# A change to a kernel

A Trainium2 kernel in Tile. Each change is traced through the code before it is run; then its result is given, and at the end why.

## The inputs

From the reference program:

~~~python
D_MODEL = 2048
BATCH = 1
SEQ = 256
DEPTH = 2
GRID_W = 64
MIX_WIDTH = D_MODEL
HALF = MIX_WIDTH // 2
HEAD_DIM = 128
NA_HEADS = HALF // HEAD_DIM
NA_WIN_ROWS_MAX = 8
NA_WIN_COLS = 16
HG_HEADS = HALF // HEAD_DIM
HG_EXPAND = 128
HG_FDIM = HG_HEADS * HG_EXPAND
HG_VDIM = HALF // HG_HEADS
HG_CHUNK = 64
POOL_WINDOWS = (2, 4, 8, 16)
POOL_GROUPS = len(POOL_WINDOWS)
POOL_GROUP_DIM = HALF // POOL_GROUPS
GQA_Q_HEADS = HALF // HEAD_DIM
GQA_KV_HEADS = 2
KV_W = GQA_KV_HEADS * HEAD_DIM
Q_BLOCK = 128
ROPE_THETA = 10000.0
FFN_HIDDEN = -(-8 * D_MODEL // (3 * 256)) * 256
AB_IN = 3 * HALF + 2 * HG_FDIM + HG_FDIM + 2 * HALF
CD_IN = HALF + HALF + 2 * KV_W
N_AB = (DEPTH + 1) // 2
N_CD = DEPTH // 2
DN_ALPHA = (2 * DEPTH) ** 0.25
DN_BETA = (8 * DEPTH) ** -0.25
LN_EPS = 1e-5
RMS_EPS = 1e-6
kernel_name = "hybrid_natten_hgrn2_pool_gqa_encoder"
_drawn_inputs = setup_inputs
def setup_inputs(seed: int = 0) -> dict:
    key = jax.random.key(seed)
    ks = jax.random.split(key, 19)
    n = jax.random.normal
    f32 = jnp.float32
    return {
        "x": n(ks[0], (BATCH, SEQ, D_MODEL), f32),
        "ab_w_in": n(ks[1], (N_AB, D_MODEL, AB_IN), f32) * D_MODEL ** -0.5,
        "ab_w_out": n(ks[2], (N_AB, MIX_WIDTH, D_MODEL), f32) * (MIX_WIDTH ** -0.5 * DN_BETA),
        "na_rpb": 0.1 * n(ks[3], (N_AB, NA_HEADS, 2 * NA_WIN_ROWS_MAX - 1, 2 * NA_WIN_COLS - 1), f32),
        "hg_lb_logits": 0.5 * n(ks[4], (N_AB, HG_FDIM), f32),
        "hg_norm_w": 1.0 + 0.1 * n(ks[5], (N_AB, HALF), f32),
        "cd_w_in": n(ks[6], (N_CD, D_MODEL, CD_IN), f32) * D_MODEL ** -0.5,
        "cd_w_out": n(ks[7], (N_CD, MIX_WIDTH, D_MODEL), f32) * (MIX_WIDTH ** -0.5 * DN_BETA),
        "pool_w": n(ks[8], (N_CD, POOL_GROUPS, POOL_GROUP_DIM, POOL_GROUP_DIM), f32) * POOL_GROUP_DIM ** -0.5,
        "pool_scale": 1.0 + 0.1 * n(ks[9], (N_CD, HALF), f32),
        "d_q_norm": 1.0 + 0.1 * n(ks[10], (N_CD, HEAD_DIM), f32),
        "d_k_norm": 1.0 + 0.1 * n(ks[11], (N_CD, HEAD_DIM), f32),
        "ln_mix_g": 1.0 + 0.1 * n(ks[12], (DEPTH, D_MODEL), f32),
        "ln_mix_b": 0.02 * n(ks[13], (DEPTH, D_MODEL), f32),
        "ffn_w_gate": n(ks[14], (DEPTH, D_MODEL, FFN_HIDDEN), f32) * D_MODEL ** -0.5,
        "ffn_w_up": n(ks[15], (DEPTH, D_MODEL, FFN_HIDDEN), f32) * D_MODEL ** -0.5,
        "ffn_w_down": n(ks[16], (DEPTH, FFN_HIDDEN, D_MODEL), f32) * (FFN_HIDDEN ** -0.5 * DN_BETA),
        "ln_ffn_g": 1.0 + 0.1 * n(ks[17], (DEPTH, D_MODEL), f32),
        "ln_ffn_b": 0.02 * n(ks[18], (DEPTH, D_MODEL), f32),
    }
def setup_inputs(seed=0):
    import zlib
    import numpy as np
    out = dict(_drawn_inputs(seed))
    spreads = {}
    factors = {'na_rpb': 8.0, 'hg_norm_w': 3.546, 'd_q_norm': 8.0, 'd_k_norm': 8.0, 'pool_scale': 2.727}
    for name, (base, spread) in spreads.items():
        noise = np.random.default_rng([zlib.crc32(name.encode()), seed]).standard_normal(out[name].shape)
        drawn = base * np.exp(spread * noise) if base else spread * noise
        out[name] = __import__('jax').numpy.asarray(drawn.astype(out[name].dtype))
    for name, factor in factors.items():
        out[name] = (out[name] * factor).astype(out[name].dtype)
    return out
~~~

## The kernel

This version passes the check below. Parts that the changes do not touch are left out, as marked.

~~~python
import math
from contextlib import ExitStack
import numpy as np
import concourse.bass as bass
import concourse.tile as tile
from concourse import mybir
from concourse._compat import with_exitstack
from concourse.masks import make_identity
F32 = mybir.dt.float32
F32R = mybir.dt.float32r
I32 = mybir.dt.int32
AF = mybir.ActivationFunctionType
ALU = mybir.AluOpType
PSUM = bass.MemoryType.PSUM
P = 128
T = 256
NT = T // P
D = 2048
KT = D // P
NCH = 512
HEADS = 8
HID = 5632
NHC = HID // NCH
# ... lines 24 to 28 left out
ALPHA = 4.0 ** 0.25
# ... lines 30 to 33 left out
A_Q, A_K, A_V, H_Q, H_FF, H_FB, H_I, H_G = (8 * i for i in range(8))
def ab_plan():
    def chunk(kind, i):
        if kind in ("g", "v"):
            return [(H_G if kind == "g" else A_V) + 4 * i + a for a in range(4)]
        first, second = {"hgz": (H_FF, H_FB), "hgq": (H_Q, H_I), "qk": (A_Q, A_K)}[kind]
        return [first + 2 * i, first + 2 * i + 1, second + 2 * i, second + 2 * i + 1]
    return [((kind, i), chunk(kind, i)) for kind, i in AB_ORDER]
def cd_plan():
    return [
        ("kv", list(range(16, 20))),
        (("q", 0), list(range(8, 12))),
        (("q", 1), list(range(12, 16))),
        (("c", 0), list(range(0, 4))),
        (("c", 1), list(range(4, 8))),
    ]
AB_ORDER = (('hgz', 0), ('hgq', 0), ('hgz', 1), ('hgq', 1), ('g', 0), ('v', 0), ('qk', 0), ('qk', 1), ('hgz', 2), ('hgq', 2), ('hgz', 3), ('hgq', 3), ('v', 1), ('qk', 2), ('qk', 3), ('g', 1))
AB_OUT_GROUPS = (2, 0, 1, 3)
CD_OUT_GROUPS = (2, 0, 3, 1)
# ... lines 53 to 62 stand in the diff
    mult, add, sub = ALU.mult, ALU.add, ALU.subtract
    cp = ctx.enter_context(tc.tile_pool(name="cp", bufs=1))
    wp = ctx.enter_context(tc.tile_pool(name="wp", bufs=1))
    ap_ = ctx.enter_context(tc.tile_pool(name="acts", bufs=1))
    sm = ctx.enter_context(tc.tile_pool(name="sm", bufs=4))
    banks = {}
    def open_banks(kind):
        if banks:
# ... lines 71 to 90 stand in the diff
        return nc.tensor.transpose(o, src, eye)
    def split(hi, lo, src):
        nc.scalar.copy(hi, src)
        return nc.vector.tensor_tensor(lo, src, hi.bitcast(F32), op=sub).ins
    pending = []
    rings = [(wp, 4)]
    turn = [0]
    def open_ring(pool, bufs):
        rings.append((pool, bufs))
        turn[0] = -12
    ahead = []
    held = [0]
    last_load = [None]
    low = []
    first = [True]
    idle_work = []
    def load_half(src, between=()):
        behind = ahead if held[0] > 0 else ()
        held[0] -= 1
        slots = [r for r in rings for _ in range(r[1])]
        pool, bufs = rings[0] if turn[0] < 0 else slots[turn[0] * 3 % len(slots) if len(slots) % 3 else turn[0] % len(slots)]
        turn[0] += 1
        with tc.high_priority(offset=400):
            raw = wp.tile([P, 2, NCH], F32, tag="raw", name="raw", bufs=4)
            hi = pool.tile([P, 2, NCH], F32R, tag="whi", name="whi", bufs=bufs)
            lo = pool.tile([P, 2, NCH], F32R, tag="wlo", name="wlo", bufs=bufs)
            parts = 1 + len(between)
            n = 2 // parts
            for i in range(parts):
                if i:
                    between[i - 1]()
                s = slice(i * n, (i + 1) * n)
                load = nc.sync.dma_start(raw[:, s, :], src[:, s, :])
                if first[0]:
                    tc.keep_in_program_order(load)
                last_load[0] = load.ins
                with ExitStack() as order:
                    for ins in behind:
                        order.enter_context(tc.issue_after(ins))
                    low.append(split(hi[:, s, :], lo[:, s, :], raw[:, s, :]))
        return hi, lo
    def two(k):
        return k, k + 1
    later = []
    def half_done(n=1):
        for entry in list(later):
            entry[0] -= n
            if entry[0] <= 0:
                later.remove(entry)
                entry[1]()
    def mm_chunk(halves, lhs, outs, tok_major=False, after=None, before=None):
        n = len(halves)
        loaded = []
        def step():
            if next(pending[0], None) is None:
                pending.pop()
        def mms(i, tok, pin=False, kks=(0, 1)):
# ... lines 148 to 158 stand in the diff
            for tok in range(NT):
                for i in range(n):
                    if pending and i >= FIRST_STEP:
                        step()
                    mms(i, tok, True)
                    if pending and tok == 0:
                        held[0] = HELD
                while pending:
                    step()
# ... lines 168 to 174 stand in the diff
                        for work in idle_work[:2]:
                            work()
                    del idle_work[:2]
                for kks in ((0,), (1,)) if before and i == 0 else ((0, 1),):
                    for tok in range(NT):
                        mms(i, tok, kks=kks)
                half_done()
            if after:
                for tok in range(NT):
                    after(tok)
    def rstd_of(var, n, scale=None, eps=LN_EPS):
        r = sm.tile([P, 8], F32, tag="rstd", name="rstd", bufs=6)
        if scale is None:
            nc.vector.tensor_scalar(r[:, :n], var, eps, None, op0=add)
        else:
            nc.vector.tensor_scalar(r[:, :n], var, scale, eps, op0=mult, op1=add)
        nc.gpsimd.tensor_tensor(r[:, :n], r[:, :n], mhalf[:, :n], op=ALU.pow)
        return r
    def new_xT():
        xh = [ap_.tile([P, KT, P], F32R, tag=f"xTh{t}", name=f"xTh{t}") for t in range(NT)]
        xl = [ap_.tile([P, KT, P], F32R, tag=f"xTl{t}", name=f"xTl{t}") for t in range(NT)]
        return xh, xl
    def new_yT():
        yh = ap_.tile([P, 4, T], F32R, tag="yTh", name="yTh", bufs=4)
        yl = ap_.tile([P, 4, T], F32R, tag="yTl", name="yTl", bufs=4)
        return yh, yl
    def x_lhs(xT):
        return lambda tok, k: (xT[0][tok][:, k, :], xT[1][tok][:, k, :])
    def y_lhs(groups):
        def f(tok, k):
            g = groups[k // 4]
            s = slice(tok * P, (tok + 1) * P)
            return g[0][:, k % 4, s], g[1][:, k % 4, s]
        return f
    def transpose4(src, hi, lo, ahead_by=0):
        t = trp()
        for k in range(4):
            transpose(t[:, k * P : (k + 1) * P], src[:, k * P : (k + 1) * P], ident)
        v = t.rearrange("p (k t) -> p k t", k=4)
        with tc.high_priority(offset=ahead_by):
            return split(hi, lo, v)
    def split_tile(pool, shape, src, tag, bufs=1):
        hi = pool.tile(shape, F32R, tag=tag + "h", name=tag + "h", bufs=bufs)
        lo = pool.tile(shape, F32R, tag=tag + "l", name=tag + "l", bufs=bufs)
# ... lines 219 to 227 stand in the diff
        return pair[0][ix], pair[1][ix]
    def new_stats():
        return [sm.tile([P, 4, 6], F32, tag=f"st{t}", name=f"st{t}", bufs=1) for t in range(NT)]
    def residual_tools(res, gam, bet, betT, stats, defer=False):
        def evac(tok, n, psum, start, last):
            r = res[tok][:, n * NCH : (n + 1) * NCH]
            if start:
                nc.vector.scalar_tensor_tensor(r, r, ALPHA, psum, op0=mult, op1=add)
            else:
                nc.vector.tensor_tensor(r, r, psum, op=add)
            if last:
                nc.vector.bn_stats(stats[tok][:, n, :], r)
        def norm(tok, xT=None, out_rows=None):
            mv = sm.tile([P, 2], F32, tag="mv", name="mv", bufs=2)
            nc.vector.bn_aggr(mv, stats[tok])
            rstd = rstd_of(mv[:, 1:2], 1)
            def cols(j):
                s = slice(j * NCH, (j + 1) * NCH)
                return res[tok][:, s], gam[:, s], bet[:, s]
            def centre(j):
                r, g, _ = cols(j)
                return nc.vector.scalar_tensor_tensor(r, r, mv[:, 0:1], g, op0=sub, op1=mult)
            def scale(j):
                r, _, b = cols(j)
                return nc.vector.scalar_tensor_tensor(r, r, rstd[:, 0:1], b, op0=mult, op1=add)
            def store(j):
                nc.sync.dma_start(out_rows[tok * P : (tok + 1) * P, j * NCH : (j + 1) * NCH], cols(j)[0])
            if out_rows is None:
                for j in range(4):
                    dve = centre(j)
                for j in range(4):
                    r = cols(j)[0]
                    act = nc.scalar.activation(r, r, AF.Copy, scale=rstd[:, 0:1])
                ahead[:] = [dve.ins, act.ins]
                pending.append(flip(tok, xT))
            else:
                for j in (3, 0, 1):
                    tc.keep_in_program_order(centre(j))
                r, _, b = cols(3)
                nc.scalar.activation(r, r, AF.Copy, scale=rstd[:, 0:1])
                nc.gpsimd.tensor_tensor(r, r, b, op=add)
                for j in (0, 1, 2):
                    if j == 2:
                        tc.keep_in_program_order(centre(j))
                    tc.keep_in_program_order(scale(j))
                    store(j)
                store(3)
        def flip(tok, xT):
            for j in range(4):
                s = slice(j * NCH, (j + 1) * NCH)
                r = res[tok][:, s]
                with tc.high_priority(offset=1000):
                    t = mxp() if j % 2 else trp()
                    for k in range(4):
                        tc.keep_in_program_order(transpose(t[:, k * P : (k + 1) * P], r[:, k * P : (k + 1) * P], ident))
                    for part in range(2):
                        for k in range(4):
                            hi, lo = xT[0][tok][:, 4 * j + k, :], xT[1][tok][:, 4 * j + k, :]
                            tk, bk = t[:, k * P : (k + 1) * P], betT[:, 4 * j + k : 4 * j + k + 1]
                            if part == 0:
                                act = nc.scalar.activation(hi, tk, AF.Identity, bias=bk)
                            else:
                                dve = nc.vector.scalar_tensor_tensor(lo, tk, bk, hi.bitcast(F32), op0=add, op1=sub)
                if defer:
                    idle_work.append(lambda r=r, s=s: nc.vector.tensor_tensor(r, r, bet[:, s], op=add))
                else:
                    nc.gpsimd.tensor_tensor(r, r, bet[:, s], op=add)
                if j == 3:
                    ahead[:] = [dve.ins, act.ins]
                yield j
        return evac, norm
    def load_gb(pool, i, which):
        g = pool.tile([P, D], F32, tag="gam", name="gam", bufs=1)
        b = pool.tile([P, D], F32, tag="bet", name="bet", bufs=1)
        nc.sync.dma_start(g, a[f"ln_{which}_g"][i : i + 1, :].to_broadcast([P, D]))
        nc.sync.dma_start(b, a[f"ln_{which}_b"][i : i + 1, :].to_broadcast([P, D]))
        bT = pool.tile([P, 64], F32, tag="betT", name="betT", bufs=1)[:, :KT]
        nc.sync.dma_start(bT, a[f"ln_{which}_bT"][i])
        return g, b, bT
    def out_proj(w, order, groups, res, gb):
        evac, norm = residual_tools(res, *gb, new_stats(), True)
        lhs = y_lhs(groups)
        xT = new_xT()
        for n in range(4):
            outs = [acc() for _ in range(NT)]
            halves = [(w[n, 2 * g + i], two(4 * g + 2 * i)) for g in order for i in range(2)]
            def after(tok):
                with tc.high_priority(offset=1000 if n == 3 else 0):
                    evac(tok, n, outs[tok], True, True)
                    if n == 3:
                        norm(tok, xT)
            mm_chunk(halves, lhs, outs, tok_major=(n == 3), after=after)
# ... lines 320 to 326 stand in the diff
            s = slice(2 * SEVEN[0], 2 * SEVEN[0] + 2 * n)
            nc.vector.tensor_tensor(xs[:, t], xT[0][t][:, s, :].bitcast(F32), xT[1][t][:, s, :].bitcast(F32), op=add)
            yield
        x11, x12, x21, x22 = (xs[:, t, e : 2 * n : 2, :] for t in range(2) for e in range(2))
        e, f, g, h = (fs[:, i] for i in range(4))
        nc.vector.tensor_tensor(e, x22, x21, op=sub)
        nc.vector.tensor_tensor(f, e, x11, op=add)
        yield
        nc.vector.tensor_tensor(g, x11, x21, op=sub)
        nc.vector.tensor_tensor(h, x12, f, op=sub)
        yield
        hi, lo = split_tile(sp, [P, 4, n, P], fs, "fm")
        for i, p in enumerate(SEVEN):
# ... lines 340 to 408 stand in the diff
        def whole(c, first):
            gouts = [acc() for _ in range(NT)]
            sil = {}
            def silu(tok):
                if sps:
                    sil[tok] = sps[0].tile([P, NCH], F32, tag=f"g{tok}", name=f"g{tok}", bufs=1)
                else:
                    sil[tok] = mix_pool.tile([P, NCH], F32, tag="sil", name="sil", bufs=3)
                nc.scalar.activation(sil[tok], gouts[tok], AF.Silu)
            mm_chunk([(w[c, i][:, :2], (2 * i, 2 * i + 1)) for i in range(8)], lhs, gouts, tok_major=first, after=silu)
            uouts = [mxp() for _ in range(NT)]
            y = new_yT()
            def gated(tok):
# ... lines 422 to 432 stand in the diff
                    if next(making[0], "end") == "end":
                        return
            later.append([1, make])
        def change_rooms():
            close_mix()
# ... lines 438 to 486 stand in the diff
        for p in probs:
            t = trp().rearrange("p (k q) -> p k q", k=NT)
            for kt in range(NT):
                for qt in range(NT):
                    transpose(t[:, kt, qt * P : (qt + 1) * P], p[:, qt, kt * P : (kt + 1) * P], ident)
            pts.append(split_tile(pool, [P, NT, T], t, "pt", 2))
        o = mxp().rearrange("p (h q) -> p h q", h=2)
        for h, pt in enumerate(pts):
            for kt in range(NT):
                mm3(o[:, h, :], v_of(h, kt), at(pt, slice(None), kt), kt == 0, kt == NT - 1)
        return o
    def exp_rows(pool, src, nm):
        e = pool.tile([P, NT, T], F32, tag="e", name="e", bufs=2)
        z = sm.tile([P, NT], F32, tag="z", name="z")
        for qt in range(NT):
            nc.scalar.activation(e[:, qt, :], src[:, qt, :], AF.Exp, bias=nm[:, qt : qt + 1], accum_out=z[:, qt : qt + 1])
        rz = sm.tile([P, NT], F32, tag="rz", name="rz")
        nc.vector.reciprocal(rz, z)
        for qt in range(NT):
            nc.vector.tensor_scalar(e[:, qt, :], e[:, qt, :], rz[:, qt : qt + 1], None, op0=mult)
        return e
    def ab_mixer(mp, xT, yT):
        x0s = [None]
        def load_x(i):
# ... lines 511 to 515 left out
            s = slice(2 * i, 2 * i + n)
            r = slice(2 * i % 4, 2 * i % 4 + n)
            x0 = x0s[0]
            def part(tok):
                with tc.high_priority(offset=400):
                    tc.keep_in_program_order(nc.sync.dma_start(x0[:, tok, r], a["xT"][tok, :, s, :]))
                    split(xT[0][tok][:, s, :], xT[1][tok][:, s, :], x0[:, tok, r])
# ... lines 523 to 530 left out
        lg, ex, rs, lbp, lb, om = (sm.tile([P, HEADS], F32, name=n, bufs=1) for n in ("lg", "ex", "rs", "lbp", "lb", "om"))
        def constants_in():
            first[0] = False
            with tc.issue_after(last_load[0]):
# ... lines 535 to 538 left out
            nc.vector.tensor_tensor(ex, lg, lg, op=sub)
            nc.scalar.activation(ex, ex, AF.Exp)
            nc.vector.reciprocal(rs, ex)
            nc.vector.tensor_tensor(lbp, ex, rs, op=mult)
            nc.vector.tensor_tensor(lb, lbp, lbp, op=sub)
            nc.vector.tensor_scalar(om, lb, -1.0, 1.0, op0=mult, op1=add)
        lhs = x_lhs(xT)
        obn, hg, vn = {}, {}, {}
        def pair(tag, bufs=2):
            return mp.tile([P, 2, T], F32, tag=tag, name=tag, bufs=bufs)
        def nat(outs, scale=None):
            t = mp.tile([P, NT, NCH], F32, tag="nat", name="nat", bufs=2)
            for tok in range(NT):
                if scale is None:
                    nc.scalar.copy(t[:, tok, :], outs[tok])
                else:
                    nc.scalar.activation(t[:, tok, :256], outs[tok][:, :256], AF.Copy, scale=scale)
                    nc.scalar.copy(t[:, tok, 256:], outs[tok][:, 256:])
# ... lines 557 to 565 left out
        def hgz(i, outs):
            t = nat(outs)
            st = {}
            for d, col in (("f", 0), ("b", 256)):
# ... lines 570 to 573 left out
                nc.scalar.activation(k, z, AF.Sigmoid, scale=-1.0)
                for h in range(2):
                    c = 2 * i + h
                    nc.vector.tensor_scalar(f[:, h, :], sg[:, h, :], om[:, c : c + 1], lb[:, c : c + 1], op0=mult, op1=add)
                    nc.vector.tensor_scalar(k[:, h, :], k[:, h, :], om[:, c : c + 1], None, op0=mult)
                st["P" + d], st["k" + d] = f, k
            hg[i] = st
        def hgq(i, outs):
            st = hg.pop(i)
# ... lines 583 to 585 left out
            for tok in range(NT):
                nc.scalar.copy(t[:, tok, :], outs[tok][:, :256])
                nc.scalar.copy(v[:, tok, :], outs[tok][:, 256:])
# ... lines 589 to 592 left out
            nc.vector.tensor_tensor(q, z, sg, op=mult)
# ... lines 594 to 597 left out
            def scores(kk, qq, cross):
                m = mxp().rearrange("p (g t) -> p g t", g=4)
                for h in range(2):
                    for s in range(NT):
                        r = 1 - s if cross else s
                        nc.tensor.matmul(
                            m[:, 2 * h + s, :],
                            kk[:, h, s * P : (s + 1) * P],
# ... lines 606 to 612 left out
            for l, m in enumerate(LEVELS + (P,)):
                def cut(x, which):
                    return x.rearrange("p h (b w m) -> p (h b) w m", w=2, m=m)[:, :, which, :]
                qq, kk = pair("qq"), pair("kk")
                nc.vector.tensor_tensor(cut(qq, 1), cut(q, 1), cut(Pf, 1), op=mult)
                nc.vector.tensor_tensor(cut(qq, 0), cut(q, 0), cut(Pb, 0), op=mult)
                nc.vector.tensor_tensor(cut(kk, 0), cut(kf, 0), cut(Qf, 0), op=mult)
                nc.vector.tensor_tensor(cut(kk, 1), cut(kb, 1), cut(Qb, 1), op=mult)
                r = scores(kk, qq, m == P)
                if l == 0:
                    nc.scalar.copy(att[:, 0], r)
                elif m == P:
                    nc.scalar.copy(att[:, 1], r)
                else:
                    nc.vector.copy_predicated(att[:, 0], mask(l), r)
                if m < P:
# ... lines 629 to 631 left out
                    nc.vector.tensor_tensor(cut(Qf, 0), cut(Qf, 0), total(Pf, 1, m - 1), op=mult)
                    nc.vector.tensor_tensor(cut(Qb, 1), cut(Qb, 1), total(Pb, 0, 0), op=mult)
                    nc.vector.tensor_tensor(cut(Pf, 1), cut(Pf, 1), total(Pf, 0, m - 1), op=mult)
                    nc.vector.tensor_tensor(cut(Pb, 0), cut(Pb, 0), total(Pb, 1, 0), op=mult)
            kk = pair("kk")
# ... lines 637 to 684 left out
        def natten(i, outs):
# ... lines 686 to 700 left out
            for h in range(2):
# ... lines 702 to 707 left out
                for qt in range(NT):
                    nc.vector.tensor_tensor_reduce(
# ... lines 710 to 712 left out
                        scale=1.0,
# ... lines 714 to 726 left out
        for c, ((kind, i), _) in enumerate(ab_plan()):
            outs = [acc() for _ in range(NT)]
# ... lines 729 to 732 left out
    def cd_constants(pool):
        cc = pool.tile([P, NT, P], F32, name="cc", bufs=1)
        sn = pool.tile([P, NT, P], F32, name="sn", bufs=1)
        nc.sync.dma_start(cc, a["rope_cos"])
        nc.sync.dma_start(sn, a["rope_sin"])
        nw = {}
        for n in ("q", "k"):
            nw[n] = pool.tile([P, P], F32, name=f"nw{n}", bufs=1)
            nc.sync.dma_start(nw[n], a[f"d_{n}_norm"][0:1, :].to_broadcast([P, P]))
        nc.vector.tensor_scalar(nw["q"], nw["q"], QSCALE, None, op0=mult)
        pscale = pool.tile([P, 64], F32, name="pscale", bufs=1)[:, :8]
        nc.sync.dma_start(pscale, a["pool_scale"])
        rcount = pool.tile([P, 4, 2, EDGE], F32, name="rcount", bufs=1)
        nc.sync.dma_start(rcount, a["rcount"])
        band = pool.tile([P, 4, NT, T], F32R, name="band", bufs=1)
        for g in range(0, 4, 2):
            s = slice(g, g + 2)
            raw = wp.tile([P, 2, NT, T], F32, tag="raw", name="braw", bufs=4)
            nc.sync.dma_start(raw, a["band"][:, s])
            nc.scalar.copy(band[:, s], raw)
        return cc, sn, nw, pscale, rcount, band
    def cd_mixer(mp, consts, xT, yT):
        cc, sn, nw, pscale, rcount, band = consts
        lhs = x_lhs(xT)
# ... lines 757 to 811 left out
        def pool(j, outs):
# ... lines 813 to 815 left out
            for gg in range(2):
# ... lines 817 to 842 left out
                for dt in range(2):
                    k = 2 * gg + dt
                    sc = pscale[:, 2 * g + dt : 2 * g + dt + 1]
                    hi, lo = yT[j][0][:, k, :], yT[j][1][:, k, :]
                    nc.scalar.activation(hi, y_ps[:, dt, :], AF.Identity, scale=sc)
                    nc.vector.scalar_tensor_tensor(lo, y_ps[:, dt, :], sc, hi.bitcast(F32), op0=mult, op1=sub)
        waiting = []
        for c, (kind, _) in enumerate(cd_plan()):
            outs = [acc() for _ in range(NT)]
# ... lines 852 to 854 left out
            elif kind[0] == "q":
                for work in waiting:
# ... lines 857 to 860 left out
            else:
                pool(kind[1], outs)
                while waiting:
                    waiting.pop()()
    xT = new_xT()
    yT = [new_yT() for _ in range(4)]
    with tc.tile_pool(name="wab", bufs=1) as wab:
        rings.append((wab, 2))
        with tc.tile_pool(name="ab", bufs=1) as mp:
            ab_mixer(mp, xT, yT)
    rings.pop()
    rp = ctx.enter_context(tc.tile_pool(name="res", bufs=1))
    res = [rp.tile([P, D], F32, name=f"res{t}") for t in range(NT)]
    for tok in range(NT):
        nc.sync.dma_start(res[tok], a["x"][tok * P : (tok + 1) * P, :])
    def later_pool(stack, name):
        return stack.enter_context(tc.tile_pool(name=name, bufs=1, reuse_waits="tile"))
    kept = ExitStack()
    def keep(name):
        return later_pool(kept, name)
    def layer_end(i, w, groups, yT, last):
        stack = ExitStack()
        open_ring(later_pool(stack, f"fr{i}"), 7 - 4 * i)
        fp = later_pool(stack, f"f{i}")
        def close():
            del rings[1:]
            stack.close()
            kept.close()
        xT = out_proj(w, groups, yT, res, load_gb(fp, i, "mix"))
        return ffn(i, xT, res, fp, close, keep, last)
    consts = []
    xT = layer_end(0, a["ab_out"], AB_OUT_GROUPS, yT, False)
    yT = [new_yT() for _ in range(4)]
    with tc.tile_pool(name="cd", bufs=1, reuse_waits="tile") as mp:
# ... lines 895 to 897 left out
def constants():
# ... lines 899 to 908 left out
    for g, w in enumerate(POOL_WINDOWS):
        lo, hi = np.clip(pos - w // 2, 0, T), np.clip(pos + w // 2, 0, T)
# ... lines 911 to 942 left out
def pairs(gate, up):
# ... lines 944 to 993 left out
~~~

## The check

Each version is built for the chip and then run in the instruction-level simulator with its race detector on. The run must end, and the outputs must be finite and agree with the reference within bounds. A version can fail by a data race, a semaphore race, a deadlock, NaN or inf, wrong values, a read of memory that it has not written, or a refusal by the build. The simulator fills memory that was never written with NaN and refuses most reads of bytes that still belong to an earlier tile. Tile gives a tile its slot at its first write; tiles of one tag take their slots in the order in which the code first writes them, while other ready work may be reordered; a deadlock over slots is found when the kernel is built.

## Change 1, to the kernel above

~~~diff
--- before.py
+++ after.py
@@ -53,10 +53,11 @@
 FIRST_STEP = 5
 HELD = 6
 FREE = 7
-PHASES = ((0, 1, 2), (3, 4, 5, 6), (7, 8, 9, 10))
-SEVEN = (5, 6, 7)
-PAIRS = (0, 1, 5, 2, 6, 3, 7, 4)
-BEHIND = (10, 4, 0)
+ROUNDS = (((2, 3), (0, 1)), ((4, 5), (2, 3)), ((6, 7), (4, 5)), ((8, 9), (6, 7)), ((10,), (8,)))
+LAST = (9, 10)
+SEVEN = (4, 5, 6, 7)
+PLAIN = (0, 1, 2, 3)
+GAPS = (2, 1, 1, 2)
 @with_exitstack
 def trunk(ctx: ExitStack, tc: tile.TileContext, a, out):
     nc = tc.nc
@@ -71,20 +72,18 @@
             banks["stack"].close()
         stack = ctx.enter_context(ExitStack())
         pool = stack.enter_context(tc.tile_pool(name="ps", bufs=1, space=PSUM, reuse_waits="tile"))
-        banks.update(stack=stack, pool=pool, kind=kind, side=0)
+        banks.update(stack=stack, pool=pool, kind=kind)
     def bank(tag, bufs):
         return banks["pool"].tile([P, NCH], F32, tag=tag, name=tag, bufs=bufs)
-    def side_bank(other=False):
-        return bank("ab"[banks["side"] ^ other] + "side", 4)
     open_banks("uses")
     mhalf = cp.tile([P, 32], F32, name="mhalf")[:, :8]
     nc.gpsimd.memset(mhalf, -0.5)
     ident = cp.tile([P, P], F32, name="ident")
     make_identity(nc, ident)
     def acc():
-        return bank("acc", 3) if banks["kind"] == "uses" else side_bank()
+        return bank("acc", 3 if banks["kind"] == "uses" else 4)
     def trp():
-        return bank("tr", 2) if banks["kind"] == "uses" else side_bank(True)
+        return bank("tr", 2) if banks["kind"] == "uses" else bank("un", 4)
     def mxp():
         return bank("mx", 3)
     def transpose(o, src, eye):
@@ -148,11 +147,15 @@
             hi, lo = loaded[i]
             for kk in kks:
                 xh, xl = lhs(tok, halves[i][1][kk])
-                first = i == 0 and kk == 0
-                last = i == n - 1 and kk == 1
-                mm3(outs[tok], (xh, xl), (hi[:, kk, :], lo[:, kk, :]), first, last, pin)
+                to = halves[i][2] if len(halves[i]) > 2 else 0
+                same = [j for j in range(n) if len(halves[j]) < 3 or halves[j][2] == to]
+                first = i == same[0] and kk == 0
+                last = i == same[-1] and kk == 1
+                o = outs[tok][to] if len(halves[i]) > 2 else outs[tok]
+                mm3(o, (xh, xl), (hi[:, kk, :], lo[:, kk, :]), first, last, pin)
         if tok_major:
-            for i, (src, _) in enumerate(halves):
+            for i, half in enumerate(halves):
+                src = half[0]
                 if pending and i >= FREE:
                     held[0] = 1
                 loaded.append(load_half(src))
@@ -168,7 +171,8 @@
                 if after:
                     after(tok)
         else:
-            for i, (src, _) in enumerate(halves):
+            for i, half in enumerate(halves):
+                src = half[0]
                 loaded.append(load_half(src, before(i) if before else ()))
                 if i >= n // 2:
                     with tc.issue_after(low[-1]):
@@ -219,9 +223,9 @@
         if src is not None:
             split(hi, lo, src)
         return hi, lo
-    def mm3(o, lhs, rhs, start, stop, pin=False):
+    def mm3(o, lhs, rhs, start, stop, pin=False, **more):
         for n, (a, b) in enumerate(((1, 0), (0, 0), (0, 1))):
-            ins = nc.tensor.matmul(o, lhs[a], rhs[b], start=start and n == 0, stop=stop and n == 2)
+            ins = nc.tensor.matmul(o, lhs[a], rhs[b], start=start and n == 0, stop=stop and n == 2, **more)
             if pin:
                 tc.keep_in_program_order(ins)
     def at(pair, *ix):
@@ -320,7 +324,7 @@
         return xT
     def forms_of(sp, xT, out):
         n = len(SEVEN)
-        xs = sp.tile([P, NT, 2 * n, P], F32, tag="rs", name="xs", bufs=1)
+        xs = sp.tile([P, NT, 2 * n, P], F32, tag="rs", name="xs", bufs=2)
         fs = sp.tile([P, 4, n, P], F32, tag="z", name="fs", bufs=1)
         yield
         for t in range(NT):
@@ -340,69 +344,97 @@
             x = lambda t, k: (xT[0][t][:, k, :], xT[1][t][:, k, :])
             e, f, g, h = (at((hi, lo), slice(None), j, i) for j in range(4))
             out[p] = {"11": x(0, 2 * p), "12": x(0, 2 * p + 1), "22": x(1, 2 * p + 1), "e": e, "f": f, "g": g, "h": h}
-    def load_seven(sp, src, behind, split_behind):
-        with ExitStack() as order:
-            order.enter_context(tc.high_priority(offset=400))
-            if behind:
-                order.enter_context(tc.issue_after(behind))
-            raw = sp.tile([P, 4, NCH], F32, tag="rs", name="rs", bufs=1)
-            hi = sp.tile([P, 7, NCH], F32R, tag="sh", name="sh", bufs=2)
-            lo = sp.tile([P, 7, NCH], F32R, tag="sl", name="sl", bufs=2)
+    def load_seven(sp, src):
+        with tc.high_priority(offset=400):
+            raw = sp.tile([P, 4, NCH], F32, tag="rs", name="rs", bufs=2)
+            hi = sp.tile([P, 4, NCH], F32R, tag="sh", name="sh", bufs=2)
+            lo = sp.tile([P, 4, NCH], F32R, tag="sl", name="sl", bufs=2)
+            zh = sp.tile([P, NCH], F32R, tag="zh", name="zh", bufs=4)
+            zl = sp.tile([P, NCH], F32R, tag="zl", name="zl", bufs=4)
             z = sp.tile([P, 4, NCH], F32, tag="z", name="z", bufs=1)
             last_load[0] = nc.sync.dma_start(raw, src).ins
-            if split_behind:
-                order.enter_context(tc.issue_after(split_behind))
-            nc.scalar.copy(hi[:, :3], raw[:, :3])
+            nc.scalar.copy(hi[:, 0], raw[:, 0])
             nc.vector.tensor_tensor(z[:, :2], raw[:, 0:3:2], raw[:, 3:4].to_broadcast([P, 2, NCH]), op=add)
             nc.vector.tensor_tensor(z[:, 2], z[:, 0], raw[:, 2], op=add)
             nc.vector.tensor_tensor(z[:, 3], z[:, 2], raw[:, 1], op=add)
-            nc.vector.tensor_tensor(lo[:, :3], raw[:, :3], hi[:, :3].bitcast(F32), op=sub)
-            split(hi[:, 3:], lo[:, 3:], z)
-        return lambda i: (hi[:, i, :], lo[:, i, :])
-    SEVEN_ORDER = ((0, "11", "p1"), (5, "f", "p6"), (3, "e", "p5"), (4, "g", "p7"), (1, "12", "c11"), (2, "h", "c12"), (6, "22", "c21"))
-    def unit(sp, pairs, sevens, w, lhs, forms, yT, opening, read=None):
-        b = {n: side_bank() for n in ("c11", "c21", "c12", "c22")}
-        begun = set()
-        left = {n: 4 * (len(pairs) - len(sevens)) // 2 for n in b}
-        for _, _, n in SEVEN_ORDER:
-            left[n] = left.get(n, 0) + len(sevens)
+            nc.vector.tensor_tensor(lo[:, 0], raw[:, 0], hi[:, 0].bitcast(F32), op=sub)
+            split(hi[:, 1:], lo[:, 1:], z[:, :3])
+            split(zh, zl, z[:, 3])
+        return lambda i: (hi[:, i, :], lo[:, i, :]), (zh, zl)
+    BEGIN = ((0, "11", "c11"), (3, "f", "c12"), (1, "e", "c22"), (2, "g", "c21"))
+    def unit(sp, w, lhs, forms, y, down, flips):
+        def run(n):
+            for _ in range(n):
+                next(down, None)
+        run(2)
+        while flips:
+            flips.pop(0)()
+        b = {n: bank("un", 4) for n in ("c11", "c12", "c22", "c21")}
+        edge = {}
+        for i, (p, gap) in enumerate(zip(SEVEN, GAPS)):
+            wt, edge[p] = load_seven(sp, w[p])
+            for j, x, name in BEGIN:
+                mm3(b[name], forms[p][x], wt(j), i == 0, i == len(SEVEN) - 1)
+            if i == len(SEVEN) - 1:
+                with tc.high_priority(offset=1000):
+                    g0, g1 = (sp.tile([P, NCH], F32, tag=n, name=n, bufs=1) for n in ("g0", "g1"))
+                    nc.scalar.copy(g0, b["c11"])
+                    nc.vector.tensor_tensor(g1, b["c12"], g0, op=sub)
+                    nc.vector.tensor_tensor(b["c12"], g1, b["c22"], op=sub)
+                    nc.vector.tensor_tensor(g1, g1, b["c21"], op=sub)
+                    nc.scalar.activation(b["c21"], g1, AF.Copy, scale=-1.0)
+                    nc.vector.tensor_tensor(b["c22"], g1, b["c22"], op=sub)
+            run(gap)
+        left = {n: 4 * len(PLAIN) // 2 + (n != "c22") * len(SEVEN) for n in b}
         def product(name, x, wt):
             left[name] -= 1
-            mm3(b[name], x, wt, name not in begun, left[name] == 0)
-            begun.add(name)
-        behind = [low[-n] if opening and n else None for n in BEHIND]
-        for p in pairs:
-            if p in sevens:
-                if "p1" not in b:
-                    b.update((n, side_bank(True)) for n in ("p1", "p6", "p5", "p7"))
-                wt = load_seven(sp, w[p], behind.pop(0), read[-1] if read and p != sevens[0] else None)
-                for i, x, name in SEVEN_ORDER:
-                    product(name, forms[p][x], wt(i))
-            else:
-                for n, ks in ((0, (2 * p, 2 * p + 1)), (1, (2 * p + 1, 2 * p))):
-                    hi, lo = load_half(w[p][:, 2 * n : 2 * n + 2])
+            mm3(b[name], x, wt, False, left[name] == 0, skip_group_check=True)
+        for p, s in zip(PLAIN, SEVEN):
+            hi, lo = load_half(w[s][:, 1:3])
+            for i, x, name in ((0, "12", "c11"), (1, "h", "c12")):
+                product(name, forms[s][x], (hi[:, i, :], lo[:, i, :]))
+            product("c21", forms[s]["22"], edge[s])
+            half_done()
+            for n, ks in ((0, (2 * p, 2 * p + 1)), (1, (2 * p + 1, 2 * p))):
+                hi, lo = load_half(w[p][:, 2 * n : 2 * n + 2])
+                for tok in range(NT):
+                    for kk in range(2):
+                        product(f"c{tok + 1}{n + 1}", lhs(tok, ks[kk]), (hi[:, kk, :], lo[:, kk, :]))
+                half_done()
+        with tc.high_priority(offset=1000):
+            for tok in range(NT):
+                g = sp.tile([P, NCH], F32, tag=f"g{tok}", name=f"g{tok}", bufs=1)
+                nc.scalar.activation(g, b[f"c{tok + 1}1"], AF.Silu)
+                nc.vector.tensor_tensor(g, g, b[f"c{tok + 1}2"], op=mult)
+                s = slice(tok * P, (tok + 1) * P)
+                flips.append(lambda g=g, s=s: transpose4(g, y[0][:, :, s], y[1][:, :, s], 1000))
+    def down_steps(w, chunks, ys, res, start):
+        lhs = y_lhs(ys)
+        for n in range(4):
+            outs = [acc() for _ in range(NT)]
+            r = [res[tok][:, n * NCH : (n + 1) * NCH] for tok in range(NT)]
+            fresh = start and n < 2
+            if not fresh:
+                with tc.high_priority(offset=400):
                     for tok in range(NT):
-                        for kk in range(2):
-                            product(f"c{tok + 1}{n + 1}", lhs(tok, ks[kk]), (hi[:, kk, :], lo[:, kk, :]))
-                    half_done()
-        with tc.high_priority(offset=1000):
-            g0, w_, v, x = (sp.tile([P, NCH], F32, tag=n, name=n, bufs=1) for n in ("g0", "g1", "u0", "u1"))
-            nc.scalar.copy(g0, b["p1"])
-            nc.vector.tensor_tensor(w_, g0, b["p6"], op=sub)
-            nc.vector.tensor_tensor(v, w_, b["p5"], op=add)
-            nc.vector.tensor_tensor(w_, w_, b["p7"], op=add)
-            nc.vector.tensor_tensor(x, w_, b["p5"], op=add)
-            nc.vector.tensor_tensor(g0, g0, b["c11"], op=add)
-            nc.scalar.activation(g0, g0, AF.Silu)
-            nc.vector.tensor_tensor(v, b["c12"], v, op=sub)
-            nc.vector.tensor_tensor(w_, w_, b["c21"], op=add)
-            nc.scalar.activation(w_, w_, AF.Silu)
-            nc.vector.tensor_tensor(x, b["c22"], x, op=sub)
-            banks["side"] ^= 1
-            for tok, (g, u) in enumerate(((g0, v), (w_, x))):
-                nc.vector.tensor_tensor(g, g, u, op=mult)
-                s = slice(tok * P, (tok + 1) * P)
-                later.append([2 + tok, lambda g=g, s=s: transpose4(g, yT[0][:, :, s], yT[1][:, :, s], 1000)])
+                        nc.scalar.activation(outs[tok], r[tok], AF.Copy, scale=ALPHA if start else 1.0)
+            steps = [(c, ci, i) for ci, c in enumerate(chunks) for i in range(2)]
+            for c, ci, i in steps:
+                hi, lo = load_half(w[n, 2 * c + i])
+                for tok in range(NT):
+                    for kk in range(2):
+                        begin = (c, i, kk) == (chunks[0], 0, 0)
+                        end = (c, i, kk) == (chunks[-1], 1, 1)
+                        x = lhs(tok, 4 * ci + 2 * i + kk)
+                        mm3(outs[tok], x, (hi[:, kk, :], lo[:, kk, :]), fresh and begin, end, skip_group_check=not fresh)
+                half_done()
+                if (c, i) == (chunks[-1], 1):
+                    for tok in range(NT):
+                        if fresh:
+                            nc.vector.scalar_tensor_tensor(r[tok], r[tok], ALPHA, outs[tok], op0=mult, op1=add)
+                        else:
+                            nc.scalar.copy(r[tok], outs[tok])
+                yield
     def ffn(layer, xT, res, mix_pool, close_mix, keep, last):
         lhs = x_lhs(xT)
         w = a[f"gu{layer}"]
@@ -422,11 +454,15 @@
                 with tc.high_priority(offset=1000):
                     nc.vector.tensor_tensor(sil[tok], sil[tok], uouts[tok], op=mult)
                 s = slice(tok * P, (tok + 1) * P)
-                later.append([(4 if first else 2) + tok, lambda: read.append(transpose4(sil[tok], y[0][:, :, s], y[1][:, :, s], 0 if first else 1000))])
+                work = lambda: transpose4(sil[tok], y[0][:, :, s], y[1][:, :, s], 0 if first else 1000)
+                if first:
+                    later.append([4 + tok, work])
+                else:
+                    flips.append(work)
             mm_chunk([(w[c, i][:, 2:], (2 * i + 1, 2 * i)) for i in range(8)], lhs, uouts, after=gated)
             return y
         stack = ExitStack()
-        forms, making, sps, read = {}, [], [], []
+        forms, making, sps, flips = {}, [], [], []
         def make():
             with tc.issue_after(low[-1]):
                 for _ in range(2):
@@ -438,49 +474,53 @@
             sps.append(later_pool(stack, f"sp{layer}"))
             making.append(forms_of(sps[0], xT, forms))
             later.append([1, make])
-        nxt = cdp = None
-        groups = {}
-        for pi, chunks in enumerate(PHASES):
-            end = pi == len(PHASES) - 1
-            for c in chunks:
-                if c < 2:
-                    groups[c] = whole(c, c == 0)
-                    if c == 0:
-                        later.append([6, change_rooms])
-                    else:
-                        open_banks("sides")
-                else:
-                    groups[c] = new_yT()
-                    unit(sps[0], PAIRS, SEVEN, w[c], lhs, forms, groups[c], pi and c == chunks[0], read if pi == 0 else None)
-            gl = [groups[c] for c in chunks]
-            if end:
-                stack.close()
-                open_banks("uses")
-                cdp = None if last else keep("cdc")
-                open_ring(keep(f"er{layer}"), 4)
-                open_ring(later_pool(stack, f"e{layer}"), 3)
-                fp = later_pool(stack, f"g{layer}")
-                nxt = None if last else new_xT()
-            stats = new_stats()
-            evac, norm = residual_tools(res, None, None, None, stats)
-            for n in range(4):
-                if cdp and n == 1:
-                    consts.extend(cd_constants(cdp))
-                if end and n == 1:
-                    evac, norm = residual_tools(res, *load_gb(fp, layer, "ffn"), stats)
-                outs = [acc() for _ in range(NT)]
-                halves = [(a[f"down{layer}"][n, 2 * c + i], two(4 * ci + 2 * i)) for ci, c in enumerate(chunks) for i in range(2)]
-                def after(tok):
-                    with tc.high_priority(offset=1000 if end and n == 3 else 0):
-                        evac(tok, n, outs[tok], pi == 0, end)
-                        if end and n == 3:
-                            norm(tok, nxt, out if last else None)
-                mm_chunk(halves, y_lhs(gl), outs, tok_major=(end and n == 3), after=after)
-            if not end:
-                banks["side"] ^= 1
-        if end:
-            rings.pop()
-            stack.close()
+        groups = {c: None for c in range(2)}
+        groups[0] = whole(0, True)
+        later.append([6, change_rooms])
+        groups[1] = whole(1, False)
+        open_banks("units")
+        wd = a[f"down{layer}"]
+        for units, chunks in ROUNDS:
+            down = down_steps(wd, chunks, [groups[c] for c in chunks], res, chunks[0] == 0)
+            for c in units:
+                groups[c] = new_yT()
+                unit(sps[0], w[c], lhs, forms, groups[c], down, flips)
+        stack.close()
+        open_banks("uses")
+        cdp = None if last else keep("cdc")
+        open_ring(keep(f"er{layer}"), 4)
+        open_ring(later_pool(stack, f"e{layer}"), 3)
+        fp = later_pool(stack, f"g{layer}")
+        nxt = None if last else new_xT()
+        stats = new_stats()
+        evac, norm = residual_tools(res, None, None, None, stats)
+        yl = y_lhs([groups[c] for c in LAST])
+        def some(ns, order):
+            return [(wd[n, 2 * LAST[ci] + i], two(4 * ci + 2 * i), j) for ci, j, n in order for i in range(2)]
+        def both(tok):
+            for j in range(2):
+                evac(tok, j, outs[tok][j], False, True)
+        outs = [[acc(), None] for _ in range(NT)]
+        for tok in range(NT):
+            outs[tok][1] = mxp()
+        def before(i):
+            if i == 2:
+                while flips:
+                    flips.pop(0)()
+            return ()
+        mm_chunk(some((0, 1), [(ci, j, j) for ci in range(2) for j in range(2)]), yl, outs, after=both, before=before)
+        if cdp:
+            consts.extend(cd_constants(cdp))
+        evac, norm = residual_tools(res, *load_gb(fp, layer, "ffn"), stats)
+        ends = [[acc(), mxp()] for _ in range(NT)]
+        def after(tok):
+            with tc.high_priority(offset=1000):
+                for j in range(2):
+                    evac(tok, 2 + j, ends[tok][j], False, True)
+                norm(tok, nxt, out if last else None)
+        mm_chunk(some((2, 3), [(ci, j, 2 + j) for j in range(2) for ci in range(2)]), yl, ends, tok_major=True, after=after)
+        rings.pop()
+        stack.close()
         return nxt
     def attend(pool, probs, v_of):
         pts = []
~~~

### Trace

1. Hunks in order.
 - Constants: `PHASES` becomes `ROUNDS` and `LAST`; `SEVEN` has four entries, `PLAIN` four, `GAPS` sums to 6.
 - Banks: kind "units" has tags `acc` 4 and `un` 4.
 - `mm_chunk`: a half may carry a third item that selects one of two output banks.
 - `mm3` forwards keywords.
 - `forms_of`, `load_seven`: `rs` bufs 2, `sh`/`sl` shrink, new tags `zh`/`zl` bufs 4.
 - `unit`: products in two stages, with VectorE/ScalarE rewriting the banks in between; `down_steps` interleaved.
 - `whole`: transposes of chunk 1 go to `flips`.
 - `ffn`: rounds, then two final `mm_chunk` calls with 8 halves each.

2. Is the algebra intact? `wt(0..3)` are raw0, z0, z1, z2, and `edge` is z3. With raw = W11, W21, W22, W12, the first stage leaves c11=p1, c12=p6, c22=p5, c21=p7. Then g1=p6-p1, c12=p6-p1-p5, g1=p6-p1-p7, c21=-g1, c22=p6-p1-p7-p5. The old end had c12-(p1-p6+p5), (p1-p6+p7)+c21 and c22-(p1-p6+p7+p5), so the signs agree. `load_half(w[s][:, 1:3])` brings W21 and W22 for "12" and "h". `left` is 8 for c22 and 12 for the others; the four `PLAIN` trips give 8 to each bank, the seven part 4 to three of them. Values close.

3. Do the rewritten banks accumulate? The four BEGIN banks are written over 512 columns with start at i == 0, and the Trainium skill's PSUM page states that VectorE and ScalarE writes leave the written bits as they are. The bits stay set, so later start=False products add. Each VectorE instruction there has one PSUM input.

4. `down_steps` seeds by ScalarE unless `start and n < 2`. Those two fresh trips use four `acc` tiles, and `acc` has four bufs, so each bank gets a full start matmul if slots rotate. The slot choice is not printed, and this stays a small open risk.

5. Are all steps of `down` taken? Two chunks give 4 × 4 = 16 steps, and two units give 2 × (2 + 6) = 16. The last round has 8 steps and one unit, 8. Does a step read a y before its transposes? In unit 2, `run(2)` reads chunk 0 only, then `flips` writes chunk 1. In unit 4 it reads chunk 2, flipped in unit 3. In the first final call `before(2)` flips chunk 10, first read at i = 4. Closed.

6. Space of `sp`, bytes per partition. Before: rs 8192, sh+sl 57344, z 8192, fm 12288, four [P, 512] tiles 8192; 94208 in all. After: rs 16384, sh+sl 32768, zh+zl 16384, z 8192, fm 16384, g0+g1 4096; 94208 again. No growth.

7. PSUM tags at the end: `outs` takes two `acc` and two `mx` of three. `ends[1][1]` is first written at i = 4 of tok 1, and the flip of `norm` takes its `mx` from i = 5 (`FIRST_STEP`). The first-write order fits the slots.

8. Weight slots in the final part. `open_ring` runs twice and each sets `turn[0] = -12`. The rings are then (wp, 4), (er, 4), (e, 3), 11 slots. `pool, bufs = rings[0] if turn[0] < 0 else slots[...]`. The first final `mm_chunk` has 2 × 2 × 2 = 8 halves, turns -12 to -5, all in wp. It is not tok_major, so each half is used by both toks at once and freed: it runs.

9. The second call, `tok_major=True`, starts at turn -4. Halves 0 to 3 have turns -4, -3, -2, -1: wp, four tiles. Half 4 has turn 0: index 0*3 % 11 = 0, wp. Half 5 has turn 1: index 3, wp. Half 6: index 6, er. Half 7: index 9, e. So six halves go to wp, whose `whi` and `wlo` have bufs 4.

10. Can half 4 take the slot of half 0? In the tok_major branch the loads are all entered first, then `for tok in range(NT): for i in range(n): ... mms(i, tok, True)`. Half 0 is read by tok 0 at i = 0 and again by tok 1 at i = 0, so its slot is free only after tok 1's matmul. Tok 0 at i = 4 reads half 4. `pin=True` calls `tc.keep_in_program_order(ins)` on each matmul, which puts tok 0, i = 4 before tok 1, i = 0. Half 4 waits for the slot of half 0, that waits for tok 1's matmul, which waits behind tok 0's matmul on half 4. This is a cycle.

11. Does something move `turn` in between? `cd_constants` and `load_gb` use direct DMAs and their own tiles, not `load_half`. `turn` changes only in `load_half` and `open_ring`, as far as printed. The `flips` are transposes and take no weight slot.

12. Did the earlier version escape for a countable reason? It ran n = 0, 1, 2 first with 24 halves, so its tok_major chunk started at turn 12: indices 3, 6, 9, 1, 4, 7, 10, 2, with three in wp, three in er, two in e. All eight fitted. The change cut the halves before it from 24 to 8, while the -12 stayed.

13. `out_proj` keeps its 24 halves before the tok_major chunk, so the first place that meets the cycle is the end of layer 0's `ffn`.

14. Weighing: values, space, PSUM tags and round counts close; the bank bits in step 4 are only a possible fault. The slot cycle of step 10 does not depend on the schedule, since the pinned order and four bufs fix it, and slot deadlocks are found when the kernel is built. The forecast is a deadlock over `whi`/`wlo` of wp, before any value is computed.

Verdict before the run: it deadlocks (chance of passing: 4 in 100).

### Result

The version deadlocked.

~~~text
DeadlockException: Deadlock detected!
Tile whi_10007 (needed by I-10010, InstTensorCopy from kernel.py::92) is waiting for a slot of tag 'whi' (without tag= or offset=, a tile's tag is its name) of pool 'wp' (bufs=4); all of that tag's slots are held by whi_10001, whi_9983, whi_9989, whi_9995.
Tile raw_10261 (needed by I-10264, InstDMACopy from kernel.py::122) is waiting for a slot of tag 'raw' (without tag= or offset=, a tile's tag is its name) of pool 'wp' (bufs=4); all of that tag's slots are held by raw_10006, raw_10012, raw_10243, raw_10255.
If the tiles on a line above must be live at the same time, raise bufs= for their tag or give some of them another tag.
  line 1031, in kernel: build(nc, arrays)
  line 1024, in build: with tile.TileContext(nc, schedule_with_timeline_sim=True) as tc:
~~~

## Trying a fix

Steps 9 and 10 found this fault. whi_10007 is half 4 of the second final call. Tag 'whi' of wp has bufs=4, and whi_9983, whi_9989, whi_9995 and whi_10001 fit halves 0 to 3. A repair must restore the old start at turn 12.

~~~diff
--- before.py
+++ after.py
@@ -514,4 +514,5 @@
         evac, norm = residual_tools(res, *load_gb(fp, layer, "ffn"), stats)
         ends = [[acc(), mxp()] for _ in range(NT)]
+        turn[0] = 12
         def after(tok):
             with tc.high_priority(offset=1000):
~~~

Turns 12 to 19 over 11 slots give 3, 6, 9, 1, 4, 7, 10, 2: three halves in wp, three in er, two in e, so all eight can stay live. The flips of chunk 10 come before the first load into er or e, and later chunks start at turn 20 as before the change. No space is added. The seeded acc banks of step 4 remain the main risk that the deadlock may have hidden. Chance of passing: 77 in 100.

The patched version passed the check.

The run confirms that the slot cycle is gone and that the seeded banks of step 4 pass in the simulator; the patched version was not run on a chip. The text before the patch says that a repair "must restore the old start at turn 12", but turn 0 also gives 3, 3, 2. The patch cures the fault for the check, adds no order and gives up no part of the change. The `-12` in `open_ring`, shared with `out_proj`, may be another place to mend; that was not tried.

## Why change 1 failed

A tok-major call needs all its weight halves live together, so the halves drawn from one pool may not exceed that pool's bufs. The rule comes from the pinned matmul order in `mm_chunk` and from Tile's slots. Before the change, the 24 halves of n = 0, 1, 2 used up the negative turns, which `load_half` sends to `rings[0]`, before the tok-major call began.

On a chip. The build stops while the instructions are being ordered, so no program exists and nothing reaches a chip.

The trace in hindsight. The forecast of a deadlock was right. Steps 8 to 10 decided it, and step 12's recount of the old 3, 3, 2 split holds.

Step 7 is false in "takes its `mx` from i = 5": the step at i = 5 runs j = 0, which uses `trp()`; `mxp()` comes with j = 1 at i = 6. Its conclusion stands.

Step 11 is loose in "their own tiles": the band loads of `cd_constants` take `tag="raw"` of `wp`, whose slots `load_half` also uses. They do not move `turn`, so its conclusion stands too.

The doubt of step 4, seeding by ScalarE before start=False products, was not settled by the failing build, which ended earlier. The patched version keeps those lines and passed, so the simulator accepts them; that settles nothing about the chip. Which layer stopped is not named; layer 0, as in step 13, is likely.

To carry over. When a change alters how many loads precede a phase that holds all its weight tiles at once, recount the ring counter from its last reset and compare the tiles drawn from each pool with that pool's bufs.
